# A change to a kernel

A Trainium2 kernel in raw Bass. Each change is traced through the code before it is run; then its result is given, and at the end why.

## The inputs

From the reference program:

~~~python
D_MODEL = 1024
BATCH = 1
SEQ = 512
DEPTH = 1
CTX_LEN = 256
GRID_W = 64
ATTN_HEADS = 8
ATTN_KV_HEADS = 2
ATTN_GROUP = ATTN_HEADS // ATTN_KV_HEADS
HEAD_DIM = 128
ROPE_AXIS_DIM = HEAD_DIM // 2
ROPE_THETA = 10000.0
Q_BLOCK = 128
GDN_HEADS = 8
GDN_DK = 128
GDN_DV = 128
GDN_CHUNK = 64
SHORT_CONV = 3
D_FF = 2816
FFN_CONV = 3
NORM_EPS = 1e-6
ATTN_Q_W = ATTN_HEADS * HEAD_DIM
ATTN_KV_W = ATTN_KV_HEADS * HEAD_DIM
GDN_QK_W = GDN_HEADS * GDN_DK
GDN_V_W = GDN_HEADS * GDN_DV
GDN_CONV_W = 2 * GDN_QK_W + GDN_V_W
IN_SPLITS = (ATTN_KV_W, ATTN_KV_W, GDN_CONV_W, 2 * GDN_HEADS, 2 * GDN_HEADS, ATTN_Q_W, GDN_V_W, 2 * D_MODEL)
CTX_COLS = 2 * ATTN_KV_W + GDN_CONV_W + 4 * GDN_HEADS
IN_COLS = CTX_COLS + ATTN_Q_W + GDN_V_W + 2 * D_MODEL
DEPTH_2 = 2
CHUNK = 64
D_MIX = D_MODEL
POOL_WIDTH = D_MIX // 4
DIFF_WIDTH = D_MIX // 2
GLA_WIDTH = D_MIX // 4
POOL_WINDOWS = (2, 4, 8, 16)
POOL_GROUPS = len(POOL_WINDOWS)
POOL_GDIM = POOL_WIDTH // POOL_GROUPS
EPS = 1e-6
def setup_inputs(seed=0):
    out = dict(first_inputs(seed))
    for name, value in second_inputs(seed + 1).items():
        if name != "x":
            out[name + "_2"] = value
    return out
def setup_inputs(seed=0):
    import zlib
    import numpy as np
    out = dict(_drawn_inputs(seed))
    spreads = {}
    factors = {'q_norm_w': 8.0,
     'k_norm_w': 8.0,
     'gdn_norm_w': 5.855,
     'ffn_conv_b': 4.752,
     'diff_lq2_2': 5.708,
     'gla_b_gate_2': 3.51,
     'gla_norm_g_2': 3.23}
    for name, (base, spread) in spreads.items():
        noise = np.random.default_rng([zlib.crc32(name.encode()), seed]).standard_normal(out[name].shape)
        drawn = base * np.exp(spread * noise) if base else spread * noise
        out[name] = jnp.asarray(drawn.astype(out[name].dtype))
    for name, factor in factors.items():
        out[name] = (out[name] * factor).astype(out[name].dtype)
    return out
~~~

## The kernel

This version passes the check below. Parts that the changes do not touch are left out, as marked.

~~~python
from contextlib import ExitStack, nullcontext
import concourse.bass as bass
import numpy as np
from concourse import mybir
F32 = mybir.dt.float32
F32R = mybir.dt.float32r
ALU = mybir.AluOpType
ACT = mybir.ActivationFunctionType
AX_X = mybir.AxisListType.X
P = 128
D = 1024
KD = D // P
LAT, CTX = 512, 256
TOK = LAT + CTX
TT, TL = TOK // P, LAT // P
EPS = 1e-6
HD = 128
# ... lines 18 to 28 left out
KF2 = FF2 // P
DH2 = 4
GLA_C = 64
NCH = LAT // GLA_C
RING = 4
# ... lines 34 to 39 stand in the diff
def _vec_columns():
    at = 0
    for name, n in (("c", 16), ("b_mod", 48), ("q_norm", 1), ("k_norm", 1), ("conv_qkv", 72),
                    ("gdn_norm", 1), ("ffn_w", 132), ("ffn_b", 44), ("final", 8), ("a_log", 16),
                    ("dt_bias", 16), ("norm1", 16), ("norm2", 16), ("final2", 8), ("diff_norm", 8),
# ... lines 45 to 50 left out
def _table_columns():
    at = 0
    for name, n in (("ones", P), ("ident", P), ("eps", 1), ("sel", 15), ("le", P), ("ge", P), ("lt", P), ("gt", P),
# ... lines 54 to 62 left out
def shape_tables():
    r, c = np.arange(P)[:, None], np.arange(P)[None, :]
    t = np.zeros((P, NTAB), np.float32)
    def put(name, a):
        t[:, TAB[name]:TAB[name] + a.shape[1]] = a
# ... lines 68 to 73 left out
    r32, c32 = r % 32, np.arange(32)[None, :]
    up = [((r32 // b) % 2 == 0) & (c32 // b == r32 // b + 1) for b in (1, 2, 4, 8, 16)]
    lo = [((c32 // b) % 2 == 0) & (r32 // b == c32 // b + 1) for b in (1, 2, 4, 8, 16)]
    put("ident32", (r32 == c32) * 1.0)
    odd = [np.arange(32) // b % 2 == 1 for b in (1, 2, 4, 8, 16)]
    put("one_up", up[0][:, odd[0]] * -1.0)
    put("one_lo", lo[0][:, ~odd[0]] * -1.0)
    put("join_up", np.concatenate([u[:, o] for u, o in zip(up[1:], odd[1:])], 1) * -1.0)
    put("join_lo", np.concatenate([u[:, ~o] for u, o in zip(lo[1:], odd[1:])], 1) * -1.0)
# ... lines 83 to 90 left out
    put("keep", np.broadcast_to((np.arange(LAT) % GLA_C != 0)[None, :] * 1.0, (P, LAT)))
    win = np.array([[POOL_WINDOWS[2 * tile + (p // 64)] for p in range(P)] for tile in range(2)])
    cnt = np.minimum(np.arange(LAT)[None, None, :] + 1, win[:, :, None])
    put("inv_count", (1.0 / cnt).transpose(1, 0, 2).reshape(P, 2 * LAT))
# ... lines 95 to 101 stand in the diff
    ang = np.stack([(row[None, :] * inv[:, None]), (col[None, :] * inv[:, None])]).astype(np.float32)
    ang = np.repeat(ang[:, None], 2, 1).reshape(P, LAT)
    rope = np.concatenate([np.cos(ang), np.sin(ang)], 1).astype(np.float32)
    return t, rope
class Signal:
    def __init__(self, sem):
        self.sem, self.base, self.total = sem, 0, 0
    def one(self):
        self.total += 1
        return self.sem, 1
    def dma(self):
        self.total += 16
        return self.sem, 16
    def at(self, n):
        return self.sem, self.base + n
def build(nc, t_vecs, t_mats, t_tabs, t_rope, t_x, t_w, out):
    with ExitStack() as top:
        signals = {}
        def sig(name):
            if name not in signals:
                signals[name] = Signal(top.enter_context(nc.semaphore(name)))
            return signals[name]
        joint = []
        def stage_block():
            return nullcontext(joint[-1]) if joint else nc.Block()
        def stage_end():
            for s in signals.values():
                s.base = s.total
        taken = {}
        def start_of(shape):
            return ROW if int(np.prod(shape)) >= ROW else 32
        def sb(ctx, name, *shape):
            taken[name] = taken.get(name, 0) + 1
            name = name if taken[name] == 1 else f"{name}_{taken[name]}"
            return ctx.enter_context(nc.sbuf_tensor(name, [P, *shape], F32, align_bytes=start_of(shape)))
        def sbr(ctx, name, *shape):
            taken[name] = taken.get(name, 0) + 1
            name = name if taken[name] == 1 else f"{name}_{taken[name]}"
            return ctx.enter_context(nc.sbuf_tensor(name, [P, *shape], F32R, align_bytes=start_of(shape)))
        def far_pair(ctx, name, *shape):
            taken[name] = taken.get(name, 0) + 1
            return tuple(ctx.enter_context(nc.sbuf_tensor(f"{name}_{part}{taken[name]}", [P, *shape], F32R, side="right",
                                                          align_bytes=ROW))
                         for part in ("hi", "lo"))
        def as_f32(a):
            return a.bitcast(F32)
        mod = sb(top, "mod", 48, 2)
        ring = sb(top, "ring", RING, UNIT)
        w_hi, w_lo = sbr(top, "w_hi", 2, UNIT), sbr(top, "w_lo", 2, UNIT)
        tabs = sb(top, "tabs", NTAB)
        vecs = sb(top, "vecs", NVEC)
        ps = top.enter_context(nc.psum_tensor("ps", [P, 8, 512], F32))
        def vec(name, i=0, n=1):
            return vecs[:, VEC[name] + i:VEC[name] + i + n]
# ... lines 156 to 175 stand in the diff
            for kind, n in (("pin", 2), ("gq", 1), ("gk", 1), ("gr", 2), ("gg", 1), ("dq", DH2), ("dk", DH2),
                            ("gv", 2), ("dv", 4)):
                part[kind] = t_w[f"in2_{layer}"][at_unit:at_unit + n]
                at_unit += n
            by_head = [part[kind][h:h + 1] for h in range(DH2) for kind in ("dk", "dq")]
            t_w = {**t_w, f"in2_{layer}": sum([part["gg"], part["gk"], part["gq"], part["gv"], part["dv"], part["pin"]] +
# ... lines 182 to 188 stand in the diff
        def stream_weights(sp, n_stage, ahead=RING, beyond=0):
            at["stage_end"] = unit_used.base + max(n_stage, 1) - (0 if ahead else 1) + beyond
# ... lines 191 to 218 stand in the diff
                                        as_f32(w_hi[:, slot, 0:width]), ALU.subtract).then_inc(*lo_ok.one())
# ... lines 220 to 230 stand in the diff
            for k in range(nk):
                for wi, xi in ((0, 0), (0, 1), (1, 0)):
                    for a, b in ((0, min(n_tok, LAT)), (LAT, n_tok)):
                        if a < b:
                            mm = nc.tensor.matmul(dst[:, a:b], w[wi][:, k * P:(k + 1) * P],
                                                  src[xi][:, k0 + k, a:b], start=start and k == wi == xi == 0,
                                                  stop=stop and k == nk - 1 and wi == 1)
            return mm
        def product_tok(pe, w, src, dst_of, n_tiles, cols, k0=0, nk=KD, start=True, stop=True):
            for t in range(n_tiles):
                for k in range(nk):
                    for xi, wi in ((0, 0), (0, 1), (1, 0)):
                        mm = nc.tensor.matmul(dst_of(t), src[xi][:, k0 + k, t * P:(t + 1) * P],
                                              w[wi][:, k * cols:(k + 1) * cols],
# ... lines 245 to 417 stand in the diff
            for k in range(KD):
                pe.wait_ge(*low.at(k + first))
                mm = product(pe, tuple(p[:, k * P:(k + 1) * P] for p in w), src, dst, LAT, k0=k, nk=1,
                             start=k == 0, stop=k == KD - 1)
# ... lines 422 to 424 left out
        def stage_attn_inputs(h, q, kk, vtok, spare, t1, rope, q_ss):
            evac = sig("gemm_evac")
            rope_in, sq_ok, ss_ok, root_ok = sig("rope_in"), sig("qk_sq"), sig("qk_ss"), sig("qk_root")
            rs_ok, n_ok, rot_ok = sig("qk_rstd"), sig("qk_normed"), sig("qk_rot")
            cos_ok, sin_ok, done = sig("qk_cos"), sig("qk_sin"), sig("qk_done")
            items = [(kk[:, i, :], TOK, "k_norm") for i in range(KV_HEADS)] + \
                    [(q[:, i, :], LAT, "q_norm") for i in range(HEADS)]
            n_items = len(items)
            with ExitStack() as s:
                sq, root = (spare[:].rearrange("p t n -> p (t n)")[:, a * 2 * TOK:(a + 1) * 2 * TOK]
                            .rearrange("p (b n) -> p b n", b=2) for a in range(2))
                with stage_block() as block:
                    @block.sync
                    def _(sp):
                        sp.dma_start(rope[:], t_rope).then_inc(*rope_in.dma())
                        stream_weights(sp, 1 + n_items)
                    @block.tensor
                    def _(pe):
                        pe.wait_ge(*sig("tabs_rest").at(0))
                        for a in range(2):
                            w = unit(pe)
                            product_tok(pe, w, h, lambda t: ps[:, 2 + t, 0:KV_HEADS * P], TT, KV_HEADS * P, k0=4 * a,
                                        nk=4, start=a == 0, stop=a == 1).then_inc(*unit_used.one())
                        for n in range(n_items + 2):
                            if 0 < n < n_items:
                                w = unit(pe)
                                pe.wait_ge(*evac.at(max(n, 2)))
                                product(pe, w, h, pair(n % 2), items[n][1]).then_inc(*unit_used.one())
                            if 1 <= n <= n_items:
                                i = n - 1
                                pe.wait_ge(*sq_ok.at(i + 1))
# ... lines 456 to 480 left out
                    def _(act):
                        split_hi(act, 0)
                        for n in range(n_items + 1):
                            if n == 1:
# ... lines 485 to 488 left out
                                nc.scalar.copy(vtok, ps[:, 2:2 + TT, 0:KV_HEADS * P]).then_inc(*evac.one())
                            if n < n_items:
# ... lines 491 to 495 left out
                                nc.scalar.activation(sq[:, n % 2, 0:m], pair(n % 2)[:, 0:m],
                                                     ACT.Square).then_inc(*sq_ok.one())
# ... lines 498 to 502 left out
                            if 0 < n <= KV_HEADS:
# ... lines 504 to 506 left out
                                nc.scalar.activation(root[:, i % 2, 0:m], pair(2)[:, 0:m], ACT.Sqrt,
                                                     scale=1.0 / HD, bias=tab("eps", 0, 1)).then_inc(*root_ok.one())
                        act.wait_ge(*ss_ok.at(n_items))
                        nc.scalar.activation(q_ss, ps[:, 4, 0:HEADS * TL], ACT.Sqrt, scale=1.0 / HD,
                                             bias=tab("eps", 0, 1)).then_inc(*root_ok.one())
                    @block.vector
                    def _(dve):
                        for j in range(3):
                            split_lo(dve, j)
                        for n in range(n_items + 2):
# ... lines 517 to 527 left out
                            for i in ((n - 2, n - 1) if n - 1 == KV_HEADS else (n - 1,) if n - 1 > KV_HEADS else
# ... lines 529 to 534 left out
                                dve.wait_ge(*rope_in.at(16))
# ... lines 536 to 542 left out
                    def _(pool):
                        pool.wait_ge(*rope_in.at(16))
                        for i in range(n_items):
# ... lines 546 to 550 left out
                            nc.gpsimd.tensor_tensor(x, x, t1[:, i % 2, :], ALU.add).then_inc(*done.one())
            stage_end()
        def stage_attention(q, kk, vtok, pt, spill, q_scale):
# ... lines 554 to 560 left out
            with ExitStack() as s:
# ... lines 562 to 568 left out
                with stage_block() as block:
                    @block.sync
                    def _(sp):
                        stream_weights(sp, 0)
                        for h in range(HEADS):
                            sp.wait_ge(*o_ok.at(h + 1))
                            sp.dma_start(spill[h], o[:, h % 2, :]).then_inc(*spilled[h % 2].dma())
# ... lines 576 to 634 left out
                    def _(act):
                        def exponentials(i):
# ... lines 637 to 639 left out
                            nc.scalar.activation(pr[:, i % 2, :], pair(i % 2)[:, 0:TOK], ACT.Exp, scale=q_scale[:, i:i + 1],
                                                 bias=nmx[:, i:i + 1],
# ... lines 642 to 659 left out
        def stage_gdn(h, q, kk, v, beta, log_a, o_tok, spill, small):
            sq_ok, ss_ok, root_ok, rs_ok, scaled = (sig("qk_sq"), sig("qk_ss"), sig("qk_root"),
                                                    sig("qk_rstd"), sig("qk_normed"))
            sq, root = (o_tok[:].rearrange("p t n -> p (t n)")[:, a * 2 * TOK:(a + 1) * 2 * TOK]
# ... lines 664 to 667 left out
            spilled, whole_ok = [sig("h_spilled0"), sig("h_spilled1")], sig("h_whole")
# ... lines 669 to 699 left out
            rows_ok, turned, mod_b = sig("mod_rows"), sig("mod_turned"), sig("mod_b")
            rest = t_w["mod_rest"]
# ... lines 702 to 729 left out
            with ExitStack() as s:
                buf = {n: sb(s, "gdn_" + n, G, QUAD * P) for n in ("E", "U", "kd", "bv", "X", "St", "Pt", "O")}
                up, tp, ysb, t64, fac, be, exact = small
# ... lines 733 to 788 left out
                def rest_done(eng, n, k, d):
                    in_bank = [(0, PIECES, 1)] + rest_at[1:] + [REST_END]
                    j = max([i for i, at_ in enumerate(in_bank) if at_[:2] < (n, k) and at_[2] == d], default=-1)
                    if j >= 0:
                        eng.wait_ge(*rows_ok.at(min(j + 1, N_REST)))
                        if j > 1:
                            eng.wait_ge(*mod_b.at(N_REST if j == N_REST else j - 1))
# ... lines 796 to 804 left out
                def rows(m):
# ... lines 806 to 813 left out
                with stage_block() as block:
                    @block.sync
                    def _(sp):
                        stream_weights(sp, GH, ahead=0)
                        for k in range(KD):
                            sp.wait_ge(*whole_ok.at(k + 1))
                            sp.dma_start(spill[k], hw[:, k % 2, :]).then_inc(*spilled[k % 2].dma())
# ... lines 821 to 824 left out
                        for i in range(2 * N_REST):
                            if i >= 4:
                                sp.wait_ge(*rest_used.at(i - 3))
                            sp.dma_start(rest_slot[i % 4], rest[i]).then_inc(*rest_in[i % 4].dma())
# ... lines 829 to 832 left out
                    def _(pool):
# ... lines 834 to 858 left out
                        def add_out(t, g):
# ... lines 860 to 864 left out
                            nc.gpsimd.tensor_tensor(dst, dst, B("O", g), ALU.add).then_inc(*lO.one())
# ... lines 866 to 869 left out
                        for k in range(KD):
                            if k >= 2:
                                pool.wait_ge(*spilled[k % 2].at(16 * (k // 2)))
                            nc.gpsimd.tensor_tensor(hw[:, k % 2, :], as_f32(h[0][:, k, 0:LAT]),
                                                    as_f32(h[1][:, k, 0:LAT]), ALU.add).then_inc(*whole_ok.one())
# ... lines 875 to 878 left out
                        pool.wait_ge(*masks_made.at(3))
                        nc.gpsimd.tensor_tensor(la_lo, log_a[:], as_f32(la_hi), ALU.subtract).then_inc(*la_split.one())
                        pool.wait_ge(*la_split.at(1))
                        nc.gpsimd.memset(t64[:], 0.0).then_inc(*zero_ok.one())
# ... lines 883 to 889 stand in the diff
                            beta_decay(1, g)
                        pool.wait_ge(*unit_used.at(n_items + 1))
                        nc.gpsimd.memset(buf["St"][:], 0.0).then_inc(*zero_ok.one())
                        nc.gpsimd.memset(buf["U"][:], 0.0).then_inc(*zero_ok.one())
# ... lines 894 to 918 left out
                    def _(act):
# ... lines 920 to 940 left out
                        def identity(n, d):
# ... lines 942 to 944 left out
                            nc.scalar.copy(by_head(tp[:, d, :], GH), tab("ident32", 0, B32).unsqueeze(1)
                                           .to_broadcast([P, GH, B32])).then_inc(*aI.one())
# ... lines 947 to 976 left out
                        nc.scalar.copy(gate_rows[0:32, :], pair(2)[0:32, 0:TOK]).then_inc(*gate_evac.one())
# ... lines 978 to 984 left out
                        nc.scalar.activation(gt[:, 2, :], gt[:, 1, :], ACT.Exp, scale=-1.0).then_inc(*ga_ok.one())
                        nc.scalar.activation(gt[:, 5, 0:16], vec("a_log", 0, 16), ACT.Exp).then_inc(*ga_ok.one())
                        act.wait_ge(*ga_ok.at(3))
                        nc.scalar.activation(gt[:, 3, :], gt[:, 2, :], ACT.Ln, bias=1.0).then_inc(*ga_ok.one())
                        for d in range(2):
                            nc.scalar.copy(mask_r[:, d, :], tab("ge" if d else "le")).then_inc(*masks_made.one())
# ... lines 991 to 998 left out
                        for n in range(n_items):
# ... lines 1000 to 1010 left out
                            if 0 <= i < n_unit:
# ... lines 1012 to 1014 left out
                                nc.scalar.activation(root[:, i % 2, 0:width(i)], sum_pair(i)[:, 0:width(i)], ACT.Sqrt,
                                                     bias=tab("eps", 0, 1)).then_inc(*root_ok.one())
                            i = n - 1
                            if 0 <= i < n_unit:
# ... lines 1019 to 1021 left out
                                nc.scalar.activation(sq[:, i % 2, 0:width(i)], dst[i][:, 0:width(i)],
                                                     ACT.Square).then_inc(*sq_ok.one())
                            if n == N_LAST - 1:
# ... lines 1025 to 1028 left out
                                nc.scalar.copy(la_hi, log_a[:]).then_inc(*masks_made.one())
# ... lines 1030 to 1350 left out
                    def _(pe):
# ... lines 1352 to 1360 left out
                        def part(name, g):
# ... lines 1362 to 1499 left out
                        def rest_columns(j):
                            for i, g in enumerate(rest_groups(j)):
                                pe.wait_ge(*rows_ok.at(g + 1))
                                for c in range(2):
                                    at_col = P + 4 * i + 2 * c
# ... lines 1505 to 1576 left out
                        for n in range(n_items):
# ... lines 1578 to 1582 left out
                            for k in range(KD if n >= N_LAST else 0):
                                mm = product(pe, tuple(p[:, k * P:(k + 1) * P] for p in w), h, bank_pair(n), TOK, k0=k,
                                             nk=1, start=k == 0, stop=k == KD - 1)
# ... lines 1586 to 1684 left out
        def stage_gdn_out(h, o_tok, gdn, attn, y, mats, spill_h, spill_attn):
            z_ok, sq_ok, ss_ok, root_ok = sig("z_silu"), sig("o_sq"), sig("o_ss"), sig("o_root")
# ... lines 1687 to 1875 left out
        def stage_project(src, x, nk, gain_of=None, load=None, sums=True, split=None, first_gain=None, arrival=None,
                          scaled_to=None, by_token=False, made=0):
# ... lines 1878 to 1966 left out
                        def high_part(n):
                            act.wait_ge(*done.at(n + 1))
                            nc.scalar.activation(split[0][0][:, n, :], x[:, n, :], ACT.Copy,
                                                 scale=split[1](n)).then_inc(*x_hi.one())
# ... lines 1971 to 1993 left out
                        def low_part(n):
                            dve.wait_ge(*x_hi.at(n + 1))
                            nc.vector.scalar_tensor_tensor(out=split[0][1][:, n, :], in0=x[:, n, :], scalar=split[1](n),
                                                           in1=as_f32(split[0][0][:, n, :]), op0=ALU.mult,
                                                           op1=ALU.subtract).then_inc(*x_lo.one())
# ... lines 1999 to 2192 left out
            def feature(n):
                return n if n < 3 else n - 6
            def bank(n):
                return n if n < 3 else (n - PIN) % 2
# ... lines 2197 to 2581 left out
                        def high_part(k, mixed):
                            act.wait_ge(*mixed)
                            nc.scalar.copy(xs[0][:, k, :], mix[:, k, :]).then_inc(*src_hi.one())
# ... lines 2585 to 2784 left out
                        def low_part(k):
                            dve.wait_ge(*src_hi.at(split_number(k)))
                            nc.vector.tensor_tensor(xs[1][:, k, :], mix[:, k, :], as_f32(xs[0][:, k, :]),
                                                    ALU.subtract).then_inc(*src_lo.one())
# ... lines 2789 to 2832 left out
        def stage_mlp1(z, mid, n_tiles, rstd, sums_of_squares=None):
# ... lines 2834 to 2978 left out
            rstd = sb(s, "rstd", LAT)
# ... lines 2980 to 3026 left out
    def put(name, a, at=0):
        c = VEC[name] + at
        vecs[:a.shape[0], c:c + a.shape[1]] = a
# ... lines 3030 to 3057 left out
    ak, av, qkv, db, da, aq, z, gates = [w[:, o[n]:o[n + 1]] for n in range(8)]
    ga, gd = _units(gates[:, :D]), _units(gates[:, D:])
    pa, pd = _units(i["w_pa"][0]), _units(i["w_pd"][0])
    up = _units(i["w_up"][0])
    mod = _units(i["w_mod"][0], 2 * P, 4)
# ... lines 3063 to 3082 left out
        up, down = _units(i["w_mlp1_2"][l]), _units(i["w_mlp2_2"][l])
        for s, half in enumerate("ab"):
# ... lines 3085 to 3091 left out
    t_w = {}
# ... lines 3093 to 3111 left out
~~~

## The check

Each version is built for the chip and then run in the instruction-level simulator with its race detector on. The run must end, and the outputs must be finite and agree with the reference within bounds. A version can fail by a data race, a semaphore race, a deadlock, NaN or inf, wrong values, a read of memory that it has not written, or a refusal by the build. The simulator fills memory that was never written with NaN and refuses most reads of bytes that still belong to an earlier tile. The race detector takes semaphore waits and drains, with what follows from them, as order. Queue order serves between TensorE's matmuls and transposes, except in the row-tile case below; on another engine it does not order a compute instruction's write after an earlier compute instruction's read, whatever the distance. It also counts as data races, when nothing orders them, two engines on one PSUM bank and 32-partition quadrant, reads included; two matmuls from different row tiles of one tiling mode into one bank and quadrant; and two Pool instructions in which different Q7 cores both read or both write the same 16 partitions, the cores being counted from each operand's start partition. A wait on an engine's compute instruction covers its earlier compute instructions. Most reads of SBUF or PSUM bytes last written under another tensor's name are refused, padding included.

## Change 1, to the kernel above

~~~diff
--- before.py
+++ after.py
@@ -34,6 +34,7 @@
 ROW = 512
 UNIT = 8 * P
 MOD_FIRST = 16
+BUFFERS = 8
 BIG = -1.0e30
 POOL_WINDOWS = (2, 4, 8, 16)
 VEC = {}
@@ -95,7 +96,7 @@
     put("mask_q", np.where(r % 64 == 0, (c < 64) * BIG, 0.0))
     put("mask_k", np.where(r % 64 == 0, (c >= 64) * 1.0, 0.0))
     put("eps", np.full((P, 1), EPS))
-    put("sel", (r % 32 == np.arange(2)[None, :]) * 1.0)
+    put("sel", (r % 32 == np.arange(4)[None, :]) * 1.0)
     tok = np.arange(LAT, dtype=np.float32)
     inv = np.float32(ROPE_THETA) ** (-np.arange(0, 64, 2, dtype=np.float32) / np.float32(64))
     row, col = np.floor(tok / GRID_W), tok % GRID_W
@@ -156,20 +157,13 @@
         def tab(name, i=0, n=P):
             return tabs[:, TAB[name] + i:TAB[name] + i + n]
         ident, ones = tab("ident"), tab("ones")
-        units, whole = [], []
-        def whole_unit(n):
-            return whole[n]
-        def add(name, split=True):
+        units = []
+        def add(name):
             units.extend(t_w[name])
-            whole.extend([not split] * len(t_w[name]))
-        first = [t_w["mod_first"][2 * g + half] for p in range(KD // 2) for g in (p, KD // 2 + p) for half in range(2)]
+        mod_units = [t_w["mod_first"][2 * g + half] for p in range(KD // 2) for g in (p, KD // 2 + p) for half in range(2)]
         av, rest = t_w["attn_in"][0:2], t_w["attn_in"][2:]
-        t_w = {**t_w, "mod_first": first[:-2], "mod_last": first[-2:], "attn_first": rest[0:1], "attn_in": av + rest[1:]}
-        add("mod_first", split=False)
-        add("attn_first")
-        add("mod_last", split=False)
-        add("attn_in")
-        for name in ("gates", "gdn_in", "z", "merge", "out", "up", "down"):
+        t_w = {**t_w, "attn_in": rest[0:1] + av + rest[1:]}
+        for name in ("attn_in", "gates", "gdn_in", "z", "merge", "out", "up", "down"):
             add(name)
         for layer in range(DEPTH2):
             part, at_unit = {}, 0
@@ -182,7 +176,6 @@
                                               by_head + [part["gr"]], [])}
             for name in ("in2", "out2", "mlp1a", "mlp2a", "mlp1b", "mlp2b"):
                 add(f"{name}_{layer}")
-        n_split = [n - sum(whole[:n]) for n in range(len(units))]
         loaded = [top.enter_context(nc.semaphore(f"unit_loaded{s}")) for s in range(RING)]
         unit_used, hi_ok, lo_ok = sig("unit_used"), sig("w_hi_made"), sig("w_lo_made")
         at = {"issued": 0, "used": 0, "hi": 0, "lo": 0}
@@ -191,28 +184,26 @@
             last = min(at["used"] + n_stage + ahead, len(units))
             for n in range(at["issued"], last):
                 m = n - RING
-                if m >= 0 and whole[m]:
-                    sp.wait_ge(unit_used.sem, m + 1)
-                elif m >= 0:
-                    sp.wait_ge(lo_ok.sem, n_split[m] + 1)
+                if m >= 0:
+                    sp.wait_ge(lo_ok.sem, m + 1)
                 w = units[n]
                 sp.dma_start(ring[:, n % RING, 0:w.shape[1]], w).then_inc(loaded[n % RING], 16)
             at["issued"] = last
         def ready_to_split(which, j):
             at[which] = max(at[which], unit_used.base)
-            while at[which] <= min(unit_used.base + j, at["stage_end"]) and at[which] < len(units) and not whole[at[which]]:
+            while at[which] <= min(unit_used.base + j, at["stage_end"]) and at[which] < len(units):
                 n = at[which]
                 at[which] += 1
-                yield n, n_split[n] % 2, units[n].shape[1]
+                yield n, n % 2, units[n].shape[1]
         def split_hi(act, j):
             for n, slot, width in ready_to_split("hi", j):
-                act.wait_ge(loaded[n % RING], 16 * (n // RING + 1))
+                act.wait_ge(loaded[n % RING], 16 * (MOD_FIRST // BUFFERS + n // RING + 1))
                 if n >= 2:
                     act.wait_ge(unit_used.sem, n - 1)
                 nc.scalar.copy(w_hi[:, slot, 0:width], ring[:, n % RING, 0:width]).then_inc(*hi_ok.one())
         def split_lo(dve, j):
             for n, slot, width in ready_to_split("lo", j):
-                dve.wait_ge(hi_ok.sem, n_split[n] + 1)
+                dve.wait_ge(hi_ok.sem, n + 1)
                 if n >= 2:
                     dve.wait_ge(unit_used.sem, n - 1)
                 nc.vector.tensor_tensor(w_lo[:, slot, 0:width], ring[:, n % RING, 0:width],
@@ -220,11 +211,8 @@
         def unit(pe):
             n = at["used"]
             at["used"] += 1
-            if whole[n]:
-                pe.wait_ge(loaded[n % RING], 16 * (n // RING + 1))
-                return ring[:, n % RING, :]
-            pe.wait_ge(lo_ok.sem, n_split[n] + 1)
-            return w_hi[:, n_split[n] % 2, :], w_lo[:, n_split[n] % 2, :]
+            pe.wait_ge(lo_ok.sem, n + 1)
+            return w_hi[:, n % 2, :], w_lo[:, n % 2, :]
         def pair(n):
             return ps[:, 2 * (n % 4):2 * (n % 4) + 2, :].rearrange("p b n -> p (b n)")
         def product(pe, w, src, dst, n_tok, k0=0, nk=KD, start=True, stop=True):
@@ -245,173 +233,219 @@
                                               start=start and k == wi == xi == 0,
                                               stop=stop and k == nk - 1 and xi == 1)
             return mm
-        def mod_rows(pe, half, dst):
-            w = unit(pe)
-            for k in range(4):
-                mm = nc.tensor.matmul(dst[32 * k:32 * k + 32, :], cs[:, 4 * half + k, :],
-                                      w[:, k * 2 * P:(k + 1) * 2 * P], start=half == 0, stop=half == 1)
-            mm.then_inc(*unit_used.one())
         norm_in = [sig(f"norm_in{k}") for k in range(KD)]
         def stage_modulation(x, h, scratch, sq_scratch, spare):
             sq_ok, add_ok, sum_ok, root_ok, rstd_ok = (sig("norm_sq"), sig("o_ss"), sig("norm_sum"), sig("norm_root"),
                                                        sig("norm_rstd"))
-            h_hi, h_whole, h_low = sig("norm_hi"), sig("norm_scaled"), sig("norm_low")
+            xn_ok, whole_ok, whole_dve = sig("x_normed"), sig("merge_gate"), sig("norm_scaled")
+            h_hi, h_low = sig("norm_hi"), sig("norm_low")
             flat = sq_scratch[:].rearrange("p h n -> p (h n)")
             sq = [flat[:, i * TOK:(i + 1) * TOK] for i in range(3)]
             acc, r = flat[:, 3 * TOK:4 * TOK], flat[:, 4 * TOK:4 * TOK + TT]
             landed, tabs_in, silu_c, mod_b = sig("vecs_landed"), sig("tabs_landed"), sig("silu_c"), sig("mod_b")
             tabs_rest, cleared = sig("tabs_rest"), sig("silu_c_zero")
             rows_ok, turned, row_ok = sig("mod_rows"), sig("mod_turned"), sig("gate_turned")
-            rows = scratch[:, :, 0:2 * P]
-            whole = spare[:, 0:2, 0:TOK]
-            n_groups = MOD_FIRST // 2
-            banks = (1, 2, 3, 6, 7)
+            rows = scratch[:, 0:4, 0:2 * P]
+            cs_scale = scratch[:, 7, 0:KD * 32].rearrange("p (k v) -> p k v", v=32)
+            whole = spare[:, 0:4, 0:TOK]
+            n_pairs = KD // 2
+            banks = (2, 3, 6, 7)
             rstd = pair(2)[:, 0:TOK]
             sums = pair(2)[:, 1024 - TT:1024]
             parts = ((0, LAT), (LAT, TOK))
-            def bank(i):
-                return ps[:, banks[i % len(banks)], :]
-            with stage_block() as block:
+            arrival = (0, 1, 4, 2, 5, 3, 6, 7)
+            on_vector = (3, 5, 7)
+            FIRST_AFTER = 13
+            mod_used = sig("pv_done")
+            more_in = [sig("attn_spilled0"), sig("attn_spilled1"), sig("h_spilled0"), sig("h_spilled1")]
+            def bank(p):
+                return ps[:, banks[p], :]
+            s = ExitStack()
+            more = sb(s, "mod_ring", BUFFERS - RING, UNIT)
+            with s, stage_block() as block:
                 @block.sync
                 def _(sp):
                     sp.dma_start(vecs[:], t_vecs).then_inc(*landed.dma())
                     sp.dma_start(tabs[:, 0:NTAB_FIRST], t_tabs[:, 0:NTAB_FIRST]).then_inc(*tabs_in.dma())
                     for k in range(KD // 2, KD):
                         sp.dma_start(x[:, k, :], t_x[k]).then_inc(*norm_in[k].dma())
-                    for n in range(MOD_FIRST + RING):
-                        m = n - RING
-                        if m >= 0 and whole_unit(m):
-                            sp.wait_ge(*unit_used.at(m + 1))
-                        elif m >= 0:
-                            sp.wait_ge(*lo_ok.at(1))
-                        sp.dma_start(ring[:, n % RING, 0:units[n].shape[1]], units[n]).then_inc(loaded[n % RING], 16)
-                        if n == MOD_FIRST:
+                    for j in range(MOD_FIRST):
+                        if j == FIRST_AFTER:
+                            sp.wait_ge(*mod_used.at(BUFFERS + 1))
+                            sp.dma_start(ring[:, 0, 0:units[0].shape[1]], units[0]).then_inc(loaded[0], 16)
+                        if j >= BUFFERS:
+                            sp.wait_ge(*mod_used.at(j - BUFFERS + 1))
+                        if j % BUFFERS < RING:
+                            sp.dma_start(ring[:, j % BUFFERS, :], mod_units[j]).then_inc(loaded[j % BUFFERS], 16)
+                        else:
+                            sp.dma_start(more[:, j % BUFFERS - RING, :],
+                                         mod_units[j]).then_inc(*more_in[j % BUFFERS - RING].dma())
+                    for n in range(1, RING):
+                        sp.wait_ge(*mod_used.at(BUFFERS + n + 1))
+                        sp.dma_start(ring[:, n, 0:units[n].shape[1]], units[n]).then_inc(loaded[n], 16)
+                        if n == 2:
                             sp.dma_start(tabs[:, NTAB_FIRST:], t_tabs[:, NTAB_FIRST:]).then_inc(*tabs_rest.dma())
-                    at["issued"] = MOD_FIRST + RING
+                    at["issued"] = RING
                 @block.gpsimd
                 def _(pool):
                     nc.gpsimd.memset(cs[:], 0.0).then_inc(*cleared.one())
+                    nc.gpsimd.memset(cs_scale, 0.0).then_inc(*cleared.one())
                 @block.scalar
                 def _(act):
-                    def row_copy(i):
-                        act.wait_ge(*unit_used.at(2 * i + 2))
-                        nc.scalar.copy(rows[:, i], bank(i)[:, 0:2 * P]).then_inc(*rows_ok.one())
-                    def h_high_part(k):
+                    def row_copy(p):
+                        act.wait_ge(*mod_used.at(4 * p + 4))
+                        nc.scalar.copy(rows[:, p], bank(p)[:, 0:2 * P]).then_inc(*rows_ok.one())
+                    def whole_part(k):
+                        act.wait_ge(*xn_ok.at(k + 1))
+                        act.wait_ge(*mod_b.at(2 * (k // 2) + 2))
+                        if k > 3:
+                            act.wait_ge(*h_low.at(k - 3))
                         for p, (a, b) in enumerate(parts):
-                            act.wait_ge(*h_whole.at(2 * k + p + 1))
-                            nc.scalar.activation(h[0][:, k, a:b], whole[:, k % 2, a:b], ACT.Identity,
-                                                 bias=mod[:, k, p:p + 1]).then_inc(*h_hi.one())
+                            mm = nc.scalar.activation(whole[:, k % 4, a:b], x[:, k, a:b], ACT.Identity,
+                                                      scale=mod[:, KD + k, p:p + 1], bias=mod[:, k, p:p + 1])
+                        mm.then_inc(*whole_ok.one())
+                    def high_part(k):
+                        if k in on_vector:
+                            act.wait_ge(*whole_dve.at(on_vector.index(k) + 1))
+                        else:
+                            act.wait_ge(*whole_ok.at(k + 1 - sum(i < k for i in on_vector)))
+                        nc.scalar.copy(h[0][:, k, :], whole[:, k % 4, :]).then_inc(*h_hi.one())
                     for k in range(KD // 2):
                         act.dma_start(x[:, k, :], t_x[k]).then_inc(*norm_in[k].dma())
                     act.wait_ge(*landed.at(16))
-                    act.wait_ge(*cleared.at(1))
-                    nc.scalar.activation(cs[:, :, 0:2], vec("c", 0, 16).rearrange("p (k v) -> p k v", v=2),
-                                         ACT.Silu).then_inc(*silu_c.one())
-                    for k in range(KD):
+                    act.wait_ge(*cleared.at(2))
+                    for c, at_col in ((cs, 0), (cs_scale, 2)):
+                        nc.scalar.activation(c[:, :, at_col:at_col + 2],
+                                             vec("c", 0, 16).rearrange("p (k v) -> p k v", v=2),
+                                             ACT.Silu).then_inc(*silu_c.one())
+                    for j, k in enumerate(arrival):
                         act.wait_ge(*norm_in[k].at(16))
-                        if k > 3:
-                            act.wait_ge(*add_ok.at(k - 3))
-                        nc.scalar.activation(sq[k % 3] if k else acc, x[:, k, :], ACT.Square).then_inc(*sq_ok.one())
-                        if k in (5, 7):
-                            row_copy((k - 5) // 2)
+                        if j > 3:
+                            act.wait_ge(*add_ok.at(j - 3))
+                        nc.scalar.activation(sq[j % 3] if j else acc, x[:, k, :], ACT.Square).then_inc(*sq_ok.one())
                     act.wait_ge(*sum_ok.at(1))
                     nc.scalar.activation(r, sums, ACT.Sqrt, scale=1.0 / D, bias=tab("eps", 0, 1)).then_inc(*root_ok.one())
-                    for i in range(2, n_groups, 2):
-                        row_copy(i)
-                        if i == n_groups - 2:
-                            at["hi"] = at["stage_end"] = MOD_FIRST - 2
-                            split_hi(act, MOD_FIRST - 2)
-                        h_high_part(i - 2)
-                        row_copy(i + 1)
-                        h_high_part(i - 1)
-                    for k in (KD - 2, KD - 1):
-                        h_high_part(k)
+                    row_copy(0)
+                    for p in range(n_pairs):
+                        if p == 1:
+                            at["stage_end"] = 0
+                            split_hi(act, 0)
+                        if p == 2:
+                            row_copy(3)
+                        whole_part(2 * p)
+                        high_part(2 * p)
+                        if p < 2:
+                            row_copy(p + 1)
+                        if 2 * p + 1 not in on_vector:
+                            whole_part(2 * p + 1)
+                        high_part(2 * p + 1)
                 @block.tensor
                 def _(pe):
-                    def mod_columns(i):
-                        pe.wait_ge(*rows_ok.at(i + 1))
+                    def group(j):
+                        slot = j % BUFFERS
+                        if slot < RING:
+                            pe.wait_ge(loaded[slot], 16 * (j // BUFFERS + 1))
+                            w = ring[:, slot, :]
+                        else:
+                            pe.wait_ge(*more_in[slot - RING].at(16 * (j // BUFFERS + 1)))
+                            w = more[:, slot - RING, :]
+                        stationary, half = (cs, cs_scale)[j // 2 % 2], j % 2
+                        for k in range(4):
+                            mm = nc.tensor.matmul(bank(j // 4)[32 * k:32 * k + 32, 0:2 * P], stationary[:, 4 * half + k, :],
+                                                  w[:, k * 2 * P:(k + 1) * 2 * P], start=j % 4 == 0, stop=j % 4 == 3)
+                        mm.then_inc(*mod_used.one())
+                    def mod_columns(p):
+                        pe.wait_ge(*rows_ok.at(p + 1))
                         for c in range(2):
-                            mm = nc.tensor.matmul(bank(i)[:, 2 * P + 2 * c:2 * P + 2 * c + 2],
-                                                  rows[:, i, c * P:(c + 1) * P], tab("sel", 0, 2), start=True, stop=True)
+                            mm = nc.tensor.matmul(bank(p)[:, 2 * P + 4 * c:2 * P + 4 * c + 4],
+                                                  rows[:, p, c * P:(c + 1) * P], tab("sel", 0, 4), start=True, stop=True)
                         mm.then_inc(*turned.one())
-                    pe.wait_ge(*silu_c.at(1))
+                    def feature(k):
+                        pe.wait_ge(*h_low.at(k + 1))
+                        return product(pe, tuple(p[:, k * P:(k + 1) * P] for p in w), h, pair(0), TOK, k0=k, nk=1,
+                                       start=k == 0, stop=k == KD - 1)
+                    pe.wait_ge(*silu_c.at(2))
                     pe.wait_ge(*tabs_in.at(16))
-                    for i in range(n_groups):
-                        if i >= len(banks):
-                            pe.wait_ge(*rows_ok.at(i - len(banks) + 1))
-                            pe.wait_ge(*mod_b.at(2 * ((i - len(banks)) // 2) + 2))
-                        if i == n_groups - 1:
-                            at["used"] = MOD_FIRST - 1
-                        for half in range(2):
-                            mod_rows(pe, half, bank(i)[:, 0:2 * P])
-                        if i in (2, 3):
-                            mod_columns(i - 2)
-                        if i == 3:
+                    for j in range(MOD_FIRST):
+                        group(j)
+                        if j == 0:
                             pe.wait_ge(*add_ok.at(KD - 1))
                             for t in range(TT):
                                 mm = nc.tensor.matmul(sums[:, t:t + 1], acc[:, t * P:(t + 1) * P], ones[:, 0:1],
                                                       start=True, stop=True)
                             mm.then_inc(*sum_ok.one())
+                        if j == 1:
                             pe.wait_ge(*rstd_ok.at(1))
                             for t in range(TT):
                                 mm = nc.tensor.matmul(rstd[:, t * P:(t + 1) * P], r[:, t:t + 1].to_broadcast([P, P]),
                                                       ident, start=True, stop=True)
                             mm.then_inc(*row_ok.one())
-                        if i == 4:
-                            mod_columns(2)
-                        if i > 3:
-                            mod_columns(i - 1)
-                    mod_columns(n_groups - 1)
-                    at["used"] = MOD_FIRST - 2
-                    w = unit(pe)
-                    at["used"] = MOD_FIRST + 1
-                    for k in range(KD):
-                        pe.wait_ge(*h_low.at(k + 1))
-                        mm = product(pe, tuple(p[:, k * P:(k + 1) * P] for p in w), h, pair(0), TOK, k0=k, nk=1,
-                                     start=k == 0, stop=k == KD - 1)
+                        if j in (4, 8, 12):
+                            mod_columns(j // 4 - 1)
+                        if j == 13:
+                            w = unit(pe)
+                            feature(0)
+                    feature(1)
+                    mod_columns(n_pairs - 1)
+                    for k in range(2, KD):
+                        mm = feature(k)
                     mm.then_inc(*unit_used.one())
                 @block.vector
                 def _(dve):
+                    def normed(k):
+                        nc.vector.tensor_tensor(x[:, k, :], x[:, k, :], rstd, ALU.mult).then_inc(*xn_ok.one())
                     def bias(p):
-                        for i, m in ((2 * p, 2 * p), (2 * p + 1, KD + 2 * p)):
-                            dve.wait_ge(*turned.at(i + 1))
+                        dve.wait_ge(*turned.at(p + 1))
+                        columns = bank(p)[:, 2 * P:2 * P + 8].rearrange("p (c v) -> p c v", v=4)
+                        for part in range(2):
+                            m = part * KD + 2 * p
                             nc.vector.scalar_tensor_tensor(
-                                out=mod[:, m:m + 2, :], in0=bank(i)[:, 2 * P:2 * P + 4].rearrange("p (j v) -> p j v", v=2),
-                                scalar=float(i % 2), in1=vec("b_mod", m, 2).unsqueeze(2).to_broadcast([P, 2, 2]),
+                                out=mod[:, m:m + 2, :], in0=columns[:, :, 2 * part:2 * part + 2], scalar=float(part),
+                                in1=vec("b_mod", m, 2).unsqueeze(2).to_broadcast([P, 2, 2]),
                                 op0=ALU.add, op1=ALU.add).then_inc(*mod_b.one())
-                        dve.wait_ge(*mod_b.at(2 * p + 2))
-                    def h_whole_part(k):
-                        if k > 1:
-                            dve.wait_ge(*h_low.at(k - 1))
+                    def whole_part(k):
+                        dve.wait_ge(*mod_b.at(2 * (k // 2) + 2))
+                        dve.wait_ge(*xn_ok.at(k + 1))
                         for p, (a, b) in enumerate(parts):
-                            nc.vector.scalar_tensor_tensor(out=whole[:, k % 2, a:b], in0=x[:, k, a:b],
-                                                           scalar=mod[:, KD + k, p:p + 1], in1=rstd[:, a:b],
-                                                           op0=ALU.mult, op1=ALU.mult).then_inc(*h_whole.one())
-                    def h_low_part(k):
-                        dve.wait_ge(*h_hi.at(2 * k + 2))
-                        for p, (a, b) in enumerate(parts):
-                            mm = nc.vector.scalar_tensor_tensor(out=h[1][:, k, a:b], in0=whole[:, k % 2, a:b],
-                                                                scalar=mod[:, k, p:p + 1], in1=as_f32(h[0][:, k, a:b]),
-                                                                op0=ALU.add, op1=ALU.subtract)
-                        mm.then_inc(*h_low.one())
-                    for k in range(1, KD):
-                        dve.wait_ge(*sq_ok.at(k + 1))
-                        if k > 1:
-                            dve.wait_ge(*add_ok.at(k - 1))
-                        nc.vector.tensor_tensor(acc, acc, sq[k % 3], ALU.add).then_inc(*add_ok.one())
+                            mm = nc.vector.tensor_scalar(whole[:, k % 4, a:b], x[:, k, a:b], mod[:, KD + k, p:p + 1],
+                                                         mod[:, k, p:p + 1], ALU.mult, ALU.add)
+                        mm.then_inc(*whole_dve.one())
+                    def low_part(k):
+                        dve.wait_ge(*h_hi.at(k + 1))
+                        nc.vector.tensor_tensor(h[1][:, k, :], whole[:, k % 4, :], as_f32(h[0][:, k, :]),
+                                                ALU.subtract).then_inc(*h_low.one())
+                    for j in range(1, KD):
+                        dve.wait_ge(*sq_ok.at(j + 1))
+                        if j > 1:
+                            dve.wait_ge(*add_ok.at(j - 1))
+                        nc.vector.tensor_tensor(acc, acc, sq[j % 3], ALU.add).then_inc(*add_ok.one())
                     dve.wait_ge(*root_ok.at(1))
                     nc.vector.reciprocal(r, r).then_inc(*rstd_ok.one())
                     dve.wait_ge(*row_ok.at(1))
-                    for k in range(KD):
-                        if k % 2 == 0:
-                            bias(k // 2)
-                        h_whole_part(k)
-                        if k > 0:
-                            h_low_part(k - 1)
-                        if k == 5:
-                            at["lo"] = MOD_FIRST - 2
-                            split_lo(dve, MOD_FIRST - 2)
-                    h_low_part(KD - 1)
+                    normed(0)
+                    normed(1)
+                    normed(2)
+                    bias(0)
+                    normed(3)
+                    normed(4)
+                    low_part(0)
+                    bias(1)
+                    normed(5)
+                    low_part(1)
+                    split_lo(dve, 0)
+                    whole_part(3)
+                    low_part(2)
+                    normed(6)
+                    bias(2)
+                    low_part(3)
+                    normed(7)
+                    whole_part(5)
+                    bias(3)
+                    low_part(4)
+                    whole_part(7)
+                    low_part(5)
+                    low_part(6)
+                    low_part(7)
             stage_end()
         def product_of_norm(pe, w, src, dst, first=1, sums_of_squares=None):
             low = sig("norm_low")
@@ -883,7 +917,7 @@
                         nc.gpsimd.memset(first_u, 0.0).then_inc(*zero_ok.one())
                         for g in range(G):
                             beta_decay(0, g)
-                        pool.wait_ge(lo_ok.sem, n_split[unit_used.base + n_items] + 1)
+                        pool.wait_ge(lo_ok.sem, unit_used.base + n_items + 1)
                         for g in range(G):
                             decay_operand(1, g)
                         for g in range(G):
~~~

### Trace

1. The hunks in order.
   - `BUFFERS = 8` is new. `sel` gets 4 columns instead of 2.
   - The unit list drops the modulation units. `mod_units` holds 16 of them, and `attn_in` becomes `rest[0:1] + av + rest[1:]`.
   - `n_split` and `whole` vanish from streaming, splitting and `unit`. `loaded` waits gain `MOD_FIRST // BUFFERS`.
   - `stage_modulation` is rewritten. It has a new buffer `mod_ring` (4 x 1024), `cs_scale` in `scratch[:, 7]`, `whole` of 4 slots, and banks 2, 3, 6, 7. The signals `pv_done`, `attn_spilled0/1`, `h_spilled0/1`, `merge_gate` and `x_normed` are taken.
   - One wait in `stage_gdn` changes to `unit_used.base + n_items + 1`.

2. `sel`. The name owns 15 columns: 128+128+1+15 = 272, so `le` starts at 272. Four columns fit, and columns 0 and 1 keep their values for other readers. Whether another `put` fills the rest is in left-out lines.

3. Unit order. Before, the split units ran rest[0], av, rest[1:]. Now unit 0 is rest[0], units 1 and 2 are av, then rest[1:]. `stage_attn_inputs` takes two av units and nine more, so `1 + n_items` = 11 still holds. All units are now split, so n equals the old `n_split[n]`, and the GDN wait keeps its meaning.

4. `loaded` counts. Slots 0..3 of `ring` get j = 0..3 and 8..11, two loads each, so 32. Unit 0 brings `loaded[0]` to 48, and `split_hi` waits for 16*(2+0+1) = 48. Unit 4 brings 64 against 16*(2+1+1) = 64. Units 1..3 give 48 likewise. PE waits 16 for j=0 and 32 for j=8.

5. Is a slot overwritten early? Load j=8 waits `mod_used.at(1)`, group 0. Load j=15 waits 8, group 7. Unit 0 waits `at(BUFFERS + 1)` = 9, so group 8, the last reader of slot 0, is done. Units 1..3 wait 10, 11, 12: groups 9..11. `more` slots get j = 4..7 and 12..15 with semaphores at 16, then 32. No semaphore has two transfers in flight. Unit 4 in the next stage waits `lo_ok` >= 1, which follows the hi copy of slot 0.

6. Borrowed signals. All are used through `.at`, and `stage_end` sets each base to its total, so printed later waits shift with it. `more_in` gets DMA increments only; `pv_done` gets PE increments only.

7. Modulation arithmetic. For p, j=4p and 4p+1 carry group p with `cs`; the next two carry group 4+p with `cs_scale`. `cs` is nonzero in columns 0:2, `cs_scale` in 2:4, both memset first (`cleared.at(2)`). Accumulation starts at j%4==0 in each quadrant and stops at 3. Rows 0,1 are shift and 2,3 scale in each 32-row block. `sel` sums the four blocks into 4 columns per c. `bias` takes `[:, c, 0:2]` to mod 2p.. and `2:4` plus 1.0 to KD+2p... The indices agree with the old ones.

8. PSUM. Could `start=True` in `mod_columns` clear a live group? It waits `rows_ok.at(p+1)`, after `mod_used.at(4p+4)`, so that bank's group is closed. Sums and rstd lie in banks 4, 5; `feature` uses banks 0, 1. ACT's `row_copy(p)` runs while PE writes bank(p+1), another bank. DVE's `bias` waits `turned`. The rstd matmuls into bank 5 wait `rstd_ok`, after ACT's read of `sums`. `normed` has one PSUM input, which is legal for VectorE.

9. Squares. j=4 writes sq[1] after `add_ok.at(1)`, the add of j=1. j=7 writes sq[1] after add 4. `arrival` holds all eight k. `normed(0)` writes x after `root_ok`, an ACT instruction behind all squares.

10. Deadlock trace. Group 0, sums, group 1, rstd, groups 2..4. `row_copy(0)` needs mod_used 4, then `mod_columns(0)`, `bias(0)`, ACT whole/high 0. `row_copy(1)` needs 8 and PE reaches 9 before `mod_columns(1)`. ACT whole/high 1, then `split_hi` needs unit 0, gated by mod_used 9: met. DVE runs `low_part(0)`, `bias(1)` (turned 2), `low_part(1)`, `split_lo`, `whole_part(3)`. ACT whole/high 2 needs mod_b 4; `row_copy(2)` needs 12, and PE runs groups 9..12 before `mod_columns(2)`. DVE `bias(2)` needs turned 3, while ACT's `high_part(3)` needs only whole_dve 1. PE at j=13 needs lo_ok 1 and h_low 1, both earlier. `row_copy(3)` needs 16; PE passes 14, 15 and `feature(1)` (h_low 2). `bias(3)` follows turned 4, and DVE before it only needs `low_part(3)` and mod_b 6. ACT `high_part(5)` needs whole_dve 2, issued before `bias(3)`. ACT `whole_part(6)` needs mod_b 8 and h_low 3. `high_part(7)` needs whole_dve 3, and `whole_part(7)` does not wait for `low_part(5)`. No cycle.

11. `whole` slots. ACT `whole_part(4)` waits h_low 1; `whole_part(6)` waits h_low 3. DVE `whole_part(5)` has no h_low wait: does it write slot 1 unordered after its own read in `low_part(1)`? It waits `mod_b.at(6)`, incremented by `bias(2)`, which DVE issues after `low_part(1)`; that covers the read, and ACT's read is behind h_hi 2. `whole_part(7)` waits mod_b 8 from `bias(3)`, issued after `low_part(3)`. Closed.

12. Counts. ACT makes whole for k = 0, 1, 2, 4, 6, counts 1..5. `high_part(4)` waits 5-1 = 4 and `high_part(6)` 7-2 = 5. DVE makes 3, 5, 7 as 1..3. h_hi and h_low run in k order. `whole_part` increments only on its second instruction, which covers the first.

13. Operands. `tensor_scalar` takes two fp32 `[P, 1]` pointers, and the Trainium skill's VectorE page requires equal dtypes, met here. x*scale+shift matches the old formula once x carries rstd.

14. x is now overwritten. Is it read later as the residual? The callers are left out; `stage_project` has a `load` argument. No printed line reads x afterwards.

15. Space. `mod_ring` adds 16 KiB, and the total cannot be formed. `spare[:, 0:4, 0:TOK]` needs four rows of 768; the attention stage views its `spare` as `p t n` and takes 3072 elements, consistent with that. `scratch` already had 8 rows. The last `feature(7)` waits h_low 8, so PE's unit_used increment stands behind the DVE and ACT reads of the stage.

16. Weighing. No printed line yields a fault. The riskiest new access is DVE's rewrite of `whole` slots 1 and 3, closed by `dve.wait_ge(*mod_b.at(2 * (k // 2) + 2))` and the order of the DVE calls. What remains are the unseen space sum and the unseen fate of x. A pass is expected.

Verdict before the run: it passes the check (chance of passing: 80 in 100).

### Result

The version passed the check. It also gave the right result on a Trainium2 chip.

## Why change 1 passed

A near version failed with a semaphore race:

~~~text
SemaphoreRace: PE (I-260) waits for semaphore $135 rope_in >= 32, which can be met by SP (I-75) (incremented it to 32) and also by SP (I-419) (incremented it to 48): on hardware the wait may pass after either.
~~~

From that version to this one:

~~~diff
--- before.py
+++ after.py
@@ -258,5 +258,5 @@
             FIRST_AFTER = 13
             mod_used = sig("pv_done")
-            more_in = [sig("rope_in"), sig("attn_spilled0"), sig("attn_spilled1"), sig("norm_stored")]
+            more_in = [sig("attn_spilled0"), sig("attn_spilled1"), sig("h_spilled0"), sig("h_spilled1")]
             def bank(p):
                 return ps[:, banks[p], :]
~~~

The easiest place to break is `more_in`, because its four semaphores are borrowed from later stages. PE waits 32 on each of them in groups 12 to 15 (for j=12, `16 * (j // BUFFERS + 1)` = 32). No later increment may be able to meet those waits.

`stage_end` only shifts bases and orders nothing. The near version used `rope_in` as `more_in[0]`. SP last waits `mod_used.at(BUFFERS + n + 1)` with n=3, which is 12 and covers groups 0 to 11. The next stage then opens with `sp.dma_start(rope[:], t_rope).then_inc(*rope_in.dma())`, with no wait before it. That load takes the semaphore to 48 while PE may still wait for 32. The message names exactly this pair of increments.

The present names are incremented again only behind `sp.wait_ge(*o_ok.at(h + 1))` or `sp.wait_ge(*whole_ok.at(k + 1))`. By then SP has also run `stream_weights(sp, 1 + n_items)`. That call issues units up to n=15 and so waits `lo_ok` for 12. The split of unit 11 waits `unit_used` for 10, and the first `unit_used` increment follows all of PE's modulation waits.

The message gives the checker's rule. The Trainium skill's DMA page says that with two DMAs in flight on one semaphore, one's early completions can fill the other's count.

The trace in hindsight. The forecast was right, but the deciding risk was not tested. Step 6 stops at "All are used through `.at`, and `stage_end` sets each base to its total". Both are true and both hold for `rope_in` too, which raced. Nothing there asks whether SP's next increment of each name comes after PE's wait for 32, or at least after the increments which that wait counts. Steps 4, 5 and 8 to 12 close the counts, slots, banks and cycles correctly.

One sentence of step 14 is too strong. "No printed line reads x afterwards" overlooks `high_part` and `low_part` of `stage_project`, which read that stage's parameter `x`; whether it is the same tensor, and whether it is loaded again first, stands in left-out lines.

Steps 14 and 15 rested on left-out callers and an unformed space total. The pass settles both: the build found room, and overwriting x did no harm. The doubt in step 2, whether another `put` fills the rest of `sel`, is settled only as far as the values came out right.

To carry over. When a semaphore is borrowed from a later stage, find its next increment there and the wait that puts it after the borrower's last wait, or after the increments which that wait counts; a shifted base alone orders nothing.
